# A change to a kernel

A Trainium2 kernel in raw Bass. Each change is traced through the code before it is run; then its result is given, and at the end why.

## The inputs

From the reference program:

~~~python
D_MODEL = 1024
BATCH = 1
SEQ = 512
DEPTH = 1
HEAD_DIM = 64
ATTN_HEADS = 8
ATTN_KV_HEADS = 2
ATTN_GROUP = ATTN_HEADS // ATTN_KV_HEADS
RET_HEADS = 8
ATTN_WIDTH = ATTN_HEADS * HEAD_DIM
KV_WIDTH = ATTN_KV_HEADS * HEAD_DIM
RET_WIDTH = RET_HEADS * HEAD_DIM
MIX_WIDTH = ATTN_WIDTH + RET_WIDTH
IN_PROJ = ATTN_WIDTH + 2 * KV_WIDTH + 4 * RET_WIDTH
WINDOW = 128
BLOCK = 128
RET_CHUNK = 128
ROPE_THETA = 10000.0
D_FF = -(-8 * D_MODEL // (3 * 256)) * 256
EPS = 1e-6
NEG_INF = -1e30
D_FF_2 = 2816
MLSTM_HEADS = 4
MLSTM_DQK = 128
MLSTM_DV = 256
MLSTM_CHUNK = 64
CONV_WIDTH = 4
FOX_HEADS = 16
FOX_DH = 64
FOX_BLOCK = 128
N_MOD = 9
MLSTM_QK = MLSTM_HEADS * MLSTM_DQK
MLSTM_V = MLSTM_HEADS * MLSTM_DV
FOX_W = FOX_HEADS * FOX_DH
MIX_SPLITS = (MLSTM_QK, MLSTM_QK, MLSTM_V, MLSTM_V, MLSTM_HEADS, MLSTM_HEADS, FOX_W, FOX_W, FOX_W, FOX_HEADS, D_MODEL, D_MODEL)
MIX_WIDTH_2 = 2 * MLSTM_QK + 2 * MLSTM_V + 2 * MLSTM_HEADS + 3 * FOX_W + FOX_HEADS + 2 * D_MODEL
def setup_inputs(seed=0):
    out = dict(first_inputs(seed))
    for name, value in second_inputs(seed + 1).items():
        if name != "x":
            out[name + "_2"] = value
    return out
def setup_inputs(seed=0):
    import zlib
    import numpy as np
    out = dict(_drawn_inputs(seed))
    spreads = {}
    factors = {'attn_norm_w': 2.814,
     'q_norm_w': 8.0,
     'k_norm_w': 8.0,
     'attn_sink': 8.0,
     'ret_norm_w': 6.735,
     'ffn_norm_w': 4.19,
     'b_ada_2': 4.579,
     'ffn1_norm_g_2': 8.0,
     'mix_norm_g_2': 8.0,
     'conv_b_2': 64.0,
     'mlstm_norm_g_2': 64.0,
     'fox_q_norm_g_2': 8.0,
     'fox_k_norm_g_2': 8.0,
     'ffn2_norm_g_2': 8.0,
     'conv_w_2': 8.0}
    for name, (base, spread) in spreads.items():
        noise = np.random.default_rng([zlib.crc32(name.encode()), seed]).standard_normal(out[name].shape)
        drawn = base * np.exp(spread * noise) if base else spread * noise
        out[name] = __import__('jax').numpy.asarray(drawn.astype(out[name].dtype))
    for name, factor in factors.items():
        out[name] = (out[name] * factor).astype(out[name].dtype)
    return out
~~~

## The kernel

This version passes the check below. Parts that the changes do not touch are left out, as marked.

~~~python
from contextlib import ExitStack
import numpy as np
import concourse.bass as bass
from concourse import mybir
F32 = mybir.dt.float32
F32R = mybir.dt.float32r
BF16 = mybir.dt.bfloat16
ALU = mybir.AluOpType
ACT = mybir.ActivationFunctionType
AX = mybir.AxisListType
P = 128
S = 512
D = 1024
KC = D // P
NB = S // P
DH = 64
FF = 2816
FC = FF // P
HALF = FC // 2
WC = KC * P
DC = HALF * P
EPS = 1e-6
NEG = -1e30
AH = 8
RH = 8
MH = 4
# ... lines 27 to 35 left out
SLAB = {}
TILE = {}
# ... lines 38 to 41 left out
    SLAB[_name], TILE[_name] = _n, _q
# ... lines 43 to 46 left out
for _name, _count in (("attn_norm", KC), ("ffn_norm", KC), ("ffn1_norm", KC), ("mix_norm", KC), ("ffn2_norm", KC),
                      ("q_norm", 1), ("k_norm", 1), ("ret_norm", RH // 2), ("sink", AH), ("decay_f", RH),
                      ("decay_b", RH), ("b_ada", NMOD * KC), ("b_gates", 1), ("b_mlstm", 6 * MH),
                      ("conv_w", 2 * MH * CONV), ("conv_b", 2 * MH), ("mlstm_norm", 2 * MH), ("b_fox", 24),
                      ("fox_q", FH // 2), ("fox_k", FH // 2), ("b_merge", 16), ("sel", MH), ("selp", FH // 2)):
    COL[_name] = _c
    _c += _count
# ... lines 54 to 60 stand in the diff
        def sb(name, shape, dt=F32, scope=ctx):
            return scope.enter_context(nc.sbuf_tensor(name, shape, dt))
        sems = {}
        def sem(name):
            if name not in sems:
                sems[name] = ctx.enter_context(nc.semaphore(name))
            return sems[name]
        def primed(count):
            return count + 1
        h = sb("h", [P, KC * S])
        xh = sb("xh", [P, KC, S], F32R)
        xl = sb("xl", [P, KC, S], F32R)
        raw = sb("raw", [P, 2, DC])
        whi = sb("whi", [P, 2, DC], F32R)
        wlo = sb("wlo", [P, 2, DC], F32R)
# ... lines 76 to 89 left out
        tmp = (sqn[:, 0, :], sqn[:, 1, :], ssum[:])
# ... lines 91 to 102 left out
        crow = sb("crow", [P, D], F32, ffs)
# ... lines 104 to 122 left out
        qall = sb("qall", [P, AH // 2, S], F32, abs_)
# ... lines 124 to 135 left out
        kf = sb("kf", [P, S], F32, abs_)
# ... lines 137 to 143 left out
        mls = ExitStack()
        ghi = sb("ghi", [P, KC * 96], F32R, mls)
        glo = sb("glo", [P, KC * 96], F32R, mls)
        zg = sb("zg", [96, S], F32, mls)
        zt = sb("zt", [96, S], F32, mls)
# ... lines 149 to 154 stand in the diff
        msm = sb("msm", [96, S], BF16, mls)
        arow = sb("arow", [MH, S], F32, mls)
        acol = sb("acol", [P, NB * MH], F32, mls)
        qz = sb("qz", [P, 2, S + CONV - 1], F32, mls)
# ... lines 159 to 205 left out
        QT = 1 + AH // 2
        def keys(b):
            return max(0, b - 1), min(NB - 1, b + 1)
        def halves(e):
            return slice(e * DH, e * DH + DH), slice(DH - e * DH, P - e * DH)
        def window(k):
            lo, hi = keys(k // 2)
# ... lines 213 to 224 stand in the diff
            return ("gates", 1) if r == 3 else ("mm_done", SLAB[FIRST[r]] + 2)
        block = ctx.enter_context(nc.Block())
        @block.sync
        def _(sp):
            for name in PRIMED:
                sp.sem_inc(sem(name), 1)
            def load(n, s, src, width):
                if not isinstance(n, int) or n >= 2:
                    sp.wait_ge(sem("w_lo"), primed(n - 1))
# ... lines 234 to 236 left out
            def load_wide(i, per, n0, k):
                n = n0 - downs_before(n0) + k
                src = w_in[n] if i is None else w_in[bass.ds(i * per + n, 1)].rearrange("a p n -> (a p) n")
# ... lines 240 to 269 left out
                    sp.dma_start(crow[:], c_in).then_inc(sem("c_in"), 16)
# ... lines 271 to 302 left out
        def _(pool):
            def low_loop(n0, count, width):
                with pool.Fori(0, count // 2) as i:
                    for s in range(2):
# ... lines 307 to 337 stand in the diff
        def _(pe):
            def slab(n, s, b, uses, ih, il, chunks, first=True, last=True, ready=None, part=None):
                lo, hi = part or (0, len(chunks))
                if lo == 0:
                    pe.wait_ge(sem("w_lo"), primed(n + 1))
                if lo == 0 and first:
# ... lines 344 to 353 stand in the diff
                        mm = nc.tensor.matmul(proj[b][:], w[:, s, W], v[:, k, :], start=first and j == 0 and a == 0,
                                              stop=last and j == len(chunks) - 1 and a == 2, skip_group_check=True)
                if hi == len(chunks):
                    mm.then_inc(sem("mm_done"), 1)
            def wide(name, i, per, s, ready=None, ih=xh, il=xl, part=None):
                slab(i * per + (SLAB[name] + s), s % 2, s % 2, i * (per // 2) + (TILE[name] + s) // 2, ih, il,
                     range(KC), ready=ready, part=part)
# ... lines 361 to 370 left out
                        pe.wait_ge(sem("z_lo"), primed(KC * r + k + 1))
# ... lines 372 to 389 left out
                pe.wait_ge(sem("w_lo"), primed(SLAB[FIRST[r]] + s + 1))
                unscaled(r, lambda k: whi[:, s, k * P:(k + 1) * P], lambda k: wlo[:, s, k * P:(k + 1) * P], dst, at, j, "mm_done")
            def down(run):
                with pe.Fori(0, KC // 2) as i:
                    for s in range(2):
                        for f in range(2):
                            n = i * 4 + (SLAB[f"down{run}"] + 2 * s + f)
                            slab(n, f, s, i + (TILE[f"down{run}"] + s) // 2, acth, actl,
                                 range(f * HALF, f * HALF + HALF), first=f == 0, last=f == 1,
                                 ready=("act_lo", run * FC))
# ... lines 400 to 444 left out
                        pe.wait_ge(sem("y_lo"), primed(t * 2 - 1))
# ... lines 446 to 454 left out
                pe.wait_ge(sem(f"evac{j}"), primed(t * 2 + (TILE["ret"] // 2 + 1)))
# ... lines 456 to 465 left out
            def ret_scores():
                for b in range(NB):
                    for e in range(2):
                        H, B = slice(e * DH, e * DH + DH), slice(b * P, (b + 1) * P)
# ... lines 470 to 481 left out
            def ret_inner(t):
                pe.wait_ge(sem("ret_decayed"), t * 2 + 2)
                for b in range(NB):
                    for e in range(2):
                        H, B = slice(e * DH, e * DH + DH), slice(b * P, (b + 1) * P)
                        nc.tensor.matmul(bank[4][H, B], rvtok[:, b, H], prob[:, e, B], start=b == 0, stop=False, skip_group_check=True)
            def ret_cross(t):
# ... lines 489 to 491 left out
                for c in range(NB):
                    for e in range(2):
                        H, C = slice(e * DH, e * DH + DH), slice(c * P, (c + 1) * P)
                        at = 1 + e * NB * DH + c
# ... lines 496 to 499 left out
                pe.wait_ge(sem("y_lo"), primed(t * 2 + 1))
                pe.wait_ge(sem("ret_sq"), t + 1)
                nc.tensor.matmul(bank[7][:], blk[:], rsq[:], start=True, stop=True).then_inc(sem("ret_ss"), 1)
            def mixing_step(t, more=True):
                for b in range(NB):
# ... lines 505 to 508 left out
                    if b == 1:
                        wide("ret", t, 4, 1, part=(0, 3))
# ... lines 511 to 518 stand in the diff
                        for j, lo, hi in RET_BESIDE[b]:
                            wide("ret", t, 4, j, part=(lo, hi))
# ... lines 521 to 525 left out
                pe.wait_ge(sem("evac0"), primed(t * 2 + (TILE["ret"] // 2 + 2)))
# ... lines 527 to 534 left out
            for p in range(N_ATT):
# ... lines 536 to 541 left out
                wide("att", 0, 2, p, part=(0, KC // 2))
                if p == 1:
                    pe.wait_ge(sem("const_ready"), 1)
                sums_and_turn(p - 1)
# ... lines 546 to 551 stand in the diff
                mixing_step(t)
            mixing_step(AH // 2 - 1, more=False)
            for s, lo, hi in ((0, 0, 2), (0, 2, KC - 1), (1, 0, KC // 2), (0, KC - 1, KC), (1, KC // 2, KC)):
                if (s, lo) == (0, 2):
                    ret_sum(AH // 2 - 1)
                wide("out", 0, 2, s, ready=("y_lo", 0), ih=yh, il=yl, part=(lo, hi))
            with pe.Fori(0, N_OUT // 2 - 1) as i:
                for s in range(2):
                    wide("out", i, 2, s + 2, ih=yh, il=yl)
# ... lines 561 to 567 stand in the diff
                for s in range(2, 4):
                    ff_slab(run, 0, s)
                with pe.Fori(0, FC // 2 - 1) as i:
# ... lines 571 to 578 left out
            unscaled(3, lambda k: ghi[:, k * 96:(k + 1) * 96], lambda k: glo[:, k * 96:(k + 1) * 96], bank[4][0:96, :], 2, 1, "gates",
                     rows=96)
# ... lines 581 to 594 left out
            def mlstm_head(hd):
                head = sel[:, bass.ds(hd, 1), :].rearrange("p a n -> p (a n)")
                for s in range(2, 5):
                    wide("mlstm", hd, 6, s)
                for j in range(2):
                    pe.wait_ge(sem(f"evac{j}"), primed(hd * 3 + (TILE["mlstm"] // 2 + 2)))
                    transpose_values(mvT[:, j, :], bank[2 + j], "m_turned")
                wide("mlstm", hd, 6, 5, part=(0, KC // 2))
                pe.wait_ge(sem("sel_ready"), MH)
                pe.wait_ge(sem("m_rows"), 6)
                nc.tensor.matmul(bank[4][:], head, msM[:], start=True, stop=True).then_inc(sem("m_bcast"), 1)
                nc.tensor.matmul(bank[5][:], head, msm[:], start=True, stop=True).then_inc(sem("m_bcast"), 1)
                for b in range(NB):
                    tr = nc.tensor.transpose(bank[6][:, b * MH:(b + 1) * MH], arow[:, b * P:(b + 1) * P], ident[0:MH, 0:MH])
                tr.then_inc(sem("m_acol"), 1)
                wide("mlstm", hd, 6, 5, part=(KC // 2, KC))
                pe.wait_ge(sem("m_qk"), primed(hd * 2 + 2))
                pe.wait_ge(sem("m_v"), hd * 2 + 2)
                mlstm_scores(hd, 0)
                mlstm_scores(hd, 1)
                pe.wait_ge(sem("m_acols"), hd + 1)
                for b in range(NB):
                    mlstm_values(hd, b)
                    if b + 2 < NB:
                        mlstm_scores(hd, b + 2)
                wide("mlstm", hd, 6, 6)
                wide("mlstm", hd, 6, 7, part=(0, 6))
                pe.wait_ge(sem("m_sq"), hd + 1)
# ... lines 623 to 629 stand in the diff
            def fox_scores(t, tt, b):
# ... lines 631 to 635 left out
                for e in range(2):
                    H = slice(e * DH, e * DH + DH)
                    nc.tensor.matmul(bank[2 + e][:, 0:W], fq[H, tt, b * P:W], fk[H, tt, 0:W], start=True, stop=False,
                                     skip_group_check=True)
                for e in range(2):
                    H = slice(e * DH, e * DH + DH)
# ... lines 642 to 653 left out
            def fox_values(t, b):
# ... lines 655 to 657 left out
                    pe.wait_ge(sem("yb_lo"), primed(t))
                for j in range(b + 1):
                    for e in range(2):
                        H = slice(e * DH, e * DH + DH)
# ... lines 662 to 720 left out
        def _(act):
            def split(i, per, n0, k, width):
                s = (n0 + k) % 2
                act.wait_ge(sem(f"raw_in{s}"), i * (8 * per) + ((n0 + k) // 2 * 16 + 16))
                if not isinstance(i, int) or i * per + n0 + k >= 2:
                    act.wait_ge(sem("mm_done"), i * per + (n0 + k - 1))
                nc.scalar.activation(whi[:, s, 0:width], raw[:, s, 0:width], ACT.Copy).then_inc(sem("w_hi"), 1)
# ... lines 728 to 753 left out
            def norm(r, shift=None, splits={}):
                act.wait_ge(sem("norm_sum"), primed(r + 1))
                inverse_root("norm", r, bank[6][:], rstd[:], D)
                for c in range(KC):
                    if c in splits:
                        split(0, 2, SLAB[FIRST[r]] + 2, splits[c], WC)
                    name, count = chunk_free(r, c)
                    act.wait_ge(sem("x_scaled"), KC * (r - 1) + c + 1)
                    act.wait_ge(sem(name), count)
                    if shift is None:
# ... lines 764 to 775 stand in the diff
                return c1("attn_norm", m)
            act.wait_ge(sem("cols_in"), 16)
            split(0, 2, 0, 0, WC)
# ... lines 779 to 817 left out
            def ret_query_decays(t):
                for d in range(2):
                    at = (t * 2 + d) * P
                    nc.scalar.activation(xi[:, at:at + P], rel[:, (2 + d) * P:(3 + d) * P], ACT.Exp,
                                         scale=lgp[:, d * 4 + t:d * 4 + t + 1]).then_inc(sem("ret_consts"), 1)
            def ret_key_decays():
                for d in range(2):
                    H = slice(d * DH, d * DH + DH)
# ... lines 826 to 900 left out
            def ff_step(run, i0):
                def step(i, ahead):
                    for jj in range(2):
# ... lines 904 to 908 left out
                        act.wait_ge(sem("evac1"), primed(i * 2 + (TILE[f"ff{run}"] // 2 + 2 * i0 + jj + 1)))
                        nc.scalar.activation(chunk(acth, j), aprod[:, jj, :], ACT.Copy).then_inc(sem("act_hi"), 1)
                return step
            def ff_first(run):
                n = SLAB[f"ff{run}"]
                act.wait_ge(sem("evac0"), primed(TILE[f"ff{run}"] // 2 + 1))
                if run > 0:
                    act.wait_ge(sem("z_bias"), (0, 1, 5)[run])
# ... lines 917 to 935 stand in the diff
                    act.preload_act_table_set("natural_log_exp_and_others")
# ... lines 937 to 942 left out
            norm(1, splits=FF_SPLITS)
            ff_steps(0, "down0")
            steps("down0", 4, N_DOWN // 4, down_step(2, "down0", scale_of(2)), "ff1")
# ... lines 946 to 952 stand in the diff
            nc.scalar.activation(zi[:], zt[64:64 + MH, :], ACT.Identity, bias=fb[64:64 + MH, 2:3]).then_inc(sem("gates_out"), 1)
            act.wait_ge(sem("g_abs"), 1)
# ... lines 955 to 965 stand in the diff
                nc.scalar.activation(qz[:, j, CONV - 1:], proj[j][:], ACT.Identity,
                                     bias=c1("b_mlstm", i * 6 + s)).then_inc(sem(f"evac{j}"), 1)
                split(i, 6, SLAB["mlstm"], s + 2, WC)
            def mlstm_weight(hd, b):
                act.wait_ge(sem("m_weighted"), primed(hd * NB + max(b - 1, 0)))
                a = acol[:, bass.ds(hd + b * MH, 1)]
# ... lines 972 to 978 stand in the diff
                    act.wait_ge(sem("m_turned"), primed(hd * 2))
# ... lines 980 to 985 stand in the diff
                    act.wait_ge(sem("m_values"), primed(hd * NB))
                    nc.scalar.activation(qk[:, j, :], cv[:, j, :], ACT.Silu).then_inc(sem("m_qk"), 1)
# ... lines 988 to 990 left out
                nc.scalar.activation(so[:, 0, :], proj[0][:], ACT.Identity,
                                     bias=c1("b_mlstm", hd * 6 + 4)).then_inc(sem("evac0"), 1)
# ... lines 993 to 1010 left out
                nc.scalar.activation(so[:, 1, :], proj[1][:], ACT.Identity,
                                     bias=c1("b_mlstm", hd * 6 + 5)).then_inc(sem("evac1"), 1)
# ... lines 1013 to 1033 left out
                for j in range(2):
                    act.wait_ge(sem("m_gated"), primed(hd * 2 + (j + 1)))
                    nc.scalar.activation(chunk(yah, hd * 2 + j), hn[:, j, :], ACT.Copy).then_inc(sem("m_yhi"), 1)
            def fox_tile(p, i, s, j, later=False):
                matmuls(i * 6 + (SLAB["fox"] + s + 1))
                act.wait_ge(sem("f_qk"), primed(p * 2))
                bias = c1("b_fox", i * 6 + s)
                nc.scalar.activation(fsq[:, j, :], proj[s % 2][:], ACT.Square, bias=bias)
                nc.scalar.activation(fraw[:, j, :], proj[s % 2][:], ACT.Identity, bias=bias).then_inc(sem(f"evac{s % 2}"), 1)
                if not later:
# ... lines 1044 to 1054 stand in the diff
                W = (k // 2 + 1) * P
                act.wait_ge(sem("negmax"), t * 8 + (UA + k + 1))
# ... lines 1057 to 1065 left out
            def fox_values(i, s):
                matmuls(i * 6 + (SLAB["fox"] + s + 1))
                nc.scalar.activation(fvraw[:], proj[s % 2][:], ACT.Identity,
                                     bias=c1("b_fox", i * 6 + s)).then_inc(sem(f"evac{s % 2}"), 1)
# ... lines 1070 to 1074 left out
            def merge_tile(j):
# ... lines 1076 to 1078 left out
                else:
                    nc.scalar.activation(sg[:, j // 2, :], proj[0][:], ACT.Identity,
                                         bias=c1("b_merge", j // 2)).then_inc(sem("evac0"), 1)
# ... lines 1082 to 1126 left out
            def merge_step(i, ahead):
                n = SLAB["merge"] + 4
                for j in range(2):
                    matmuls(i * 4 + (n + 2 * j + 1))
                    act.wait_ge(sem("evac1"), primed(i * 2 + (TILE["merge"] // 2 + j + 1)))
                    nc.scalar.activation(sg[:, j, :], proj[0][:], ACT.Sigmoid,
                                         bias=c1("b_merge", i * 2 + (j + 2))).then_inc(sem("evac0"), 1)
# ... lines 1134 to 1150 left out
        def _(dve):
# ... lines 1152 to 1162 left out
            def z_low(r, m, weight):
                dve.wait_ge(sem("z_hi"), m + (KC * r + 1))
                V.scalar_tensor_tensor(chunk(xl, m), chunk(h, m), weight(m), chunk(xh, m).bitcast(F32), ALU.mult,
                                       ALU.subtract).then_inc(sem("z_lo"), 1)
# ... lines 1167 to 1197 stand in the diff
            dve.wait_ge(sem("cols_in"), 16)
            for c in range(KC):
# ... lines 1200 to 1208 left out
            def att_scaled(p):
                matmuls(p + 1)
                if p == 0:
                    dve.wait_ge(sem("norm_rstd"), 1)
                if p > 1:
                    dve.wait_ge(sem("rope_raw"), p - 1)
                V.tensor_tensor(pT[:, p % 2, :] if p < QT else vraw[:], proj[p % 2][:], rstd[:], ALU.mult).then_inc(sem(f"evac{p % 2}"), 1)
# ... lines 1216 to 1227 left out
            def normed_rope(p, dst):
                for part in range(2):
                    rope_part(p, p % 2, 6, part)
                dve.wait_ge(sem("rope_part"), p * 2 + 2)
                V.tensor_tensor(rt[:, 0, :], rt[:, 0, :], rt[:, 1, :], ALU.add).then_inc(sem("rope_sum"), 1)
                dve.wait_ge(sem("rope_sum"), p + 1)
                dve.wait_ge(sem("rope_rstd"), p + 1)
                V.tensor_tensor(dst, rt[:, 0, :], rr[:], ALU.mult).then_inc(sem("rope_out"), 1)
# ... lines 1236 to 1264 left out
            def ret_decayed(t, e):
                dve.wait_ge(sem("ret_scores"), t * 2 + (e + 1))
                D = band[:, e * P:(e + 1) * P].unsqueeze(1).to_broadcast([P, NB, P])
# ... lines 1268 to 1295 left out
            def ret_decay_logs(t):
# ... lines 1297 to 1300 left out
                for e in range(2):
                    at = slice(e * NB * DH, (e + 1) * NB * DH)
                    V.tensor_scalar(gpat[:, at], rel[:, 4 * P + 2 + at.start:4 * P + 2 + at.stop], gam[:, bass.ds(t * 2 + e, 1)], None,
                                    ALU.mult).then_inc(sem("ret_g"), 1)
                for e in range(2):
# ... lines 1306 to 1316 stand in the diff
                V.tensor_tensor(chunk(yl, t * 2 + 1), ry[:], chunk(yh, t * 2 + 1).bitcast(F32),
                                ALU.subtract).then_inc(sem("y_lo"), 1)
            def mixing_step(t, more=True, tail=True):
                for b in range(NB):
                    if b > 0:
# ... lines 1322 to 1335 stand in the diff
                        ret_tile(t, 1)
                ret_queries(t)
# ... lines 1338 to 1345 left out
                V.tensor_tensor(chunk(yl, t * 2), bank[7][:], chunk(yh, t * 2).bitcast(F32), ALU.subtract).then_inc(sem("y_lo"), 1)
# ... lines 1347 to 1354 left out
            for e in range(2):
                H = slice(e * DH, e * DH + DH)
                V.tensor_copy(lgp[H, :].rearrange("p (d t) -> p d t", d=2), lg[H, :].rearrange("p (d t e) -> p d t e", d=2, e=2)[:, :, :, e]
                              ).then_inc(sem("lgp"), 1)
            for p in range(QT):
                if p == QT - 1:
# ... lines 1361 to 1372 stand in the diff
            dve.wait_ge(sem("rel_in"), 16)
            dve.wait_ge(sem("ret_consts"), 12)
            mixing_step(0, tail=False)
# ... lines 1376 to 1381 stand in the diff
                    return lambda m: c1("ffn_norm", m)
                return lambda m: scl[:, bass.ds(m + (r - 2) * KC, 1)] if not isinstance(m, int) else scl[:, m + (r - 2) * KC:m + (r - 2) * KC + 1]
            def add_tile(name, per, r, gate, i, s, last=False):
                m = i * 2 + s
                matmuls(i * (2 * per) + (SLAB[name] + per * (s + 1)))
                V.scalar_tensor_tensor(chunk(h, m), proj[s][:], gate(m), chunk(h, m), ALU.mult,
                                       ALU.add).then_inc(sem(f"evac{s}"), 1)
# ... lines 1389 to 1435 left out
            def ff_beside_ada(run, i, r0, i0):
                for jj in range(2):
                    if i0 or jj:
# ... lines 1439 to 1444 stand in the diff
            def modulations(r0, r1, v0, v1):
                at = slice(3 * r0 * KC, 3 * r1 * KC)
                V.tensor_tensor(modc[:, at], modc[:, at], col[:, COL["b_ada"] + at.start:COL["b_ada"] + at.stop],
                                ALU.add).then_inc(sem("mod"), 1)
# ... lines 1449 to 1456 left out
                for r in range(r0, r1):
                    sh = modc[:, 3 * r * KC:(3 * r + 1) * KC]
                    V.tensor_copy(shs[:, r, :, 0], sh).then_inc(sem("shift_hi"), 1)
                    dve.wait_ge(sem("shift_hi"), r + 1)
                    V.tensor_tensor(shs[:, r, :, 1], sh, shs[:, r, :, 0].bitcast(F32), ALU.subtract).then_inc(sem("shifts"), 1)
# ... lines 1462 to 1468 stand in the diff
            with dve.Fori(0, FC // 2 - ADA0) as i:
# ... lines 1470 to 1498 left out
            def gates_scaled():
# ... lines 1500 to 1504 left out
                V.tensor_tensor(fb[R, 2:3], fb[R, 2:3], c1("b_gates", rows=R), ALU.add).then_inc(sem("g_bias"), 1)
# ... lines 1506 to 1509 left out
            dve.wait_ge(sem("evac0"), primed(TILE["mlstm"] // 2 + 1))
            V.tensor_scalar(qz[:, 0, CONV - 1:], qz[:, 0, CONV - 1:], fb[:, 3:4], c1("b_mlstm"), ALU.add,
                            ALU.add).then_inc(sem("m_first"), 1)
# ... lines 1513 to 1518 stand in the diff
            V.scalar_tensor_tensor(lf[:], zg[0:48, :], 0.0, zt[0:48, :], ALU.min, ALU.subtract).then_inc(sem("log_f"), 1)
# ... lines 1520 to 1548 stand in the diff
                    dve.wait_ge(sem("m_qk"), primed(hd * 2))
                    cw = lambda tap: c1("conv_w", hd * (2 * CONV) + (j * CONV + tap))
                    V.tensor_scalar(cv[:, j, :], qz[:, j, 0:S], cw(0), c1("conv_b", hd * 2 + j), ALU.mult,
                                    ALU.add).then_inc(sem("m_tap"), 1)
                    for tap in range(1, CONV):
                        dve.wait_ge(sem("m_tap"), hd * (2 * (CONV - 1)) + (j * (CONV - 1) + tap))
                        V.scalar_tensor_tensor(cv[:, j, :], qz[:, j, tap:tap + S], cw(tap), cv[:, j, :], ALU.mult,
                                               ALU.add).then_inc(sem("m_tap" if tap < CONV - 1 else "m_conv"), 1)
            def mlstm_head(hd, more=True):
                dve.wait_ge(sem("m_nM"), hd + 1)
                for b in range(NB):
                    ins = V.tensor_tensor(nMd[:, b * P:(b + 1) * P], nM[:, b * P:(b + 1) * P], ge[:], ALU.add)
                ins.then_inc(sem("m_nMd"), 1)
                for b in range(NB):
                    W = S - b * P
                    dve.wait_ge(sem("m_D"), hd * NB + (b + 1))
                    dve.wait_ge(sem("m_scores"), hd * NB + (b + 1))
                    dve.wait_ge(sem("m_values"), primed(hd * NB + max(b - 1, 0)))
                    V.scalar_tensor_tensor(sT[:, b % 2, 0:W], bank[2 + b % 2][:, 0:W], DQK ** -0.5, Dm[:, b % 2, 0:W], ALU.mult,
                                           ALU.mult).then_inc(sem("m_weighted"), 1)
                dve.wait_ge(sem("m_values"), primed(hd * NB + NB))
                dve.wait_ge(sem("m_emm"), hd + 1)
                dve.wait_ge(sem("m_y"), primed(hd * 2))
                V.tensor_scalar(mxr[:, 0, :], bank[7][:], -1.0, None, ALU.mult).then_inc(sem("m_den"), 1)
                dve.wait_ge(sem("m_den"), hd * 4 + 1)
                V.tensor_tensor(mxr[:, 0, :], mxr[:, 0, :], bank[7][:], ALU.max).then_inc(sem("m_den"), 1)
                dve.wait_ge(sem("m_den"), hd * 4 + 2)
                V.tensor_tensor(mxr[:, 0, :], mxr[:, 0, :], emm[:], ALU.max).then_inc(sem("m_den"), 1)
                dve.wait_ge(sem("m_den"), hd * 4 + 3)
                V.reciprocal(mxr[:, 1, :], mxr[:, 0, :]).then_inc(sem("m_den"), 1)
                dve.wait_ge(sem("m_den"), hd * 4 + 4)
                for j in range(2):
                    V.tensor_tensor(hm[:, j, :], bank[5 + j][:], mxr[:, 1, :], ALU.mult).then_inc(sem("m_out"), 1)
                dve.wait_ge(sem("m_rstd"), hd + 1)
                for j in range(2):
                    V.scalar_tensor_tensor(hn[:, j, :], hm[:, j, :], c1("mlstm_norm", hd * 2 + j), hrs[:], ALU.mult,
                                           ALU.mult).then_inc(sem("m_normed"), 1)
                dve.wait_ge(sem("m_sig"), hd * 2 + 2)
                dve.wait_ge(sem("m_normed"), primed(hd * 2 + 2))
                for j in range(2):
                    V.tensor_tensor(hn[:, j, :], hn[:, j, :], so[:, j, :], ALU.mult).then_inc(sem("m_gated"), 1)
                if more:
                    convolve(hd + 1)
                for j in range(2):
                    dve.wait_ge(sem("m_yhi"), hd * 2 + (j + 1))
                    V.tensor_tensor(chunk(yal, hd * 2 + j), hn[:, j, :], chunk(yah, hd * 2 + j).bitcast(F32),
                                    ALU.subtract).then_inc(sem("m_y"), 1)
# ... lines 1596 to 1641 left out
                V.tensor_tensor(chunk(ybl, t), bank[7][:], chunk(ybh, t).bitcast(F32), ALU.subtract).then_inc(sem("yb_lo"), 1)
# ... lines 1643 to 1726 left out
    ret = [tile(w_in, slice(r0 + j * RW + t * P, r0 + j * RW + (t + 1) * P)) for t in range(RH // 2) for j in range(4)]
# ... lines 1728 to 1747 left out
    for at, c in gate_rows:
# ... lines 1749 to 1778 left out
~~~

## The check

Each version is built for the chip and then run in the instruction-level simulator with its race detector on. The run must end, and the outputs must be finite and agree with the reference within bounds. A version can fail by a data race, a semaphore race, a deadlock, NaN or inf, wrong values, a read of memory that it has not written, or a refusal by the build. The simulator fills memory that was never written with NaN and refuses most reads of bytes that still belong to an earlier tile.

## Change 1, to the kernel above

~~~diff
--- before.py
+++ after.py
@@ -54,7 +54,7 @@
 NCOL = _c
 PRIMED = ("act_lo", "ada_acc", "evac0", "evac1", "f_qk", "m_conv", "m_nMd", "m_out", "m_qk", "m_turned", "m_values",
           "m_weighted", "m_gated", "m_normed", "m_y", "mg", "mg_lo", "norm_sum", "probs_scaled", "rope_out", "row_split", "ssum",
-          "w_lo", "x_lo0", "x_lo1", "y_lo", "yb_lo", "z_lo")
+          "w_lo", "x_lo", "y_lo", "yb_lo", "z_lo")
 def build(nc, x_in, cols_in, const_in, rel_in, w_in, wd_in, ada_in, c_in, gates_in, out):
     ctx = ExitStack()
     with ctx:
@@ -149,6 +149,7 @@
         zi = sb("zi", [MH, S], F32, mls)
         zrow = sb("zrow", [48, S], F32, mls)
         lf = sb("lf", [48, S], F32, mls)
+        mf = sb("mf", [36, S], F32, mls)
         cs = sb("cs", [48, S], F32, mls)
         gsp = sb("gsp", [48, 3, S], BF16, mls)
         msM = sb("msM", [96, S], BF16, mls)
@@ -213,12 +214,6 @@
             return (hi - lo + 1) * P
         FIRST = {1: "ff0", 2: "ff1", 3: "mlstm", 4: "ff2"}
         NORM = (1, 2, 4)
-        POOL_LOW = (1, 3)
-        def lows_done(r, k):
-            if k in POOL_LOW:
-                return "x_lo1", primed((r - 1) * len(POOL_LOW) + POOL_LOW.index(k) + 1)
-            mine = [c for c in range(KC) if c not in POOL_LOW]
-            return "x_lo0", primed((r - 1) * len(mine) + mine.index(k) + 1)
         def chunk_free(r, c):
             if c < KC - 1:
                 return "z_used", (r - 1) * (KC - 1) + c + 1
@@ -307,31 +302,27 @@
                         pool.wait_ge(sem("w_hi"), i * 2 + (n0 + s + 1))
                         nc.gpsimd.tensor_tensor(wlo[:, s, 0:width], raw[:, s, 0:width], whi[:, s, 0:width].bitcast(F32),
                                                 ALU.subtract).then_inc(sem("w_lo"), 1)
-            def low(n, s):
-                pool.wait_ge(sem("w_hi"), n + 1)
-                nc.gpsimd.tensor_tensor(wlo[:, s, 0:WC], raw[:, s, 0:WC], whi[:, s, 0:WC].bitcast(F32),
-                                        ALU.subtract).then_inc(sem("w_lo"), 1)
-            def norm_low(r, c):
-                pool.wait_ge(sem("x_hi"), KC * (r - 1) + c + 1)
-                nc.gpsimd.tensor_tensor(xl[:, c, :], tmp[c % 3], xh[:, c, :].bitcast(F32), ALU.subtract).then_inc(sem("x_lo1"), 1)
-            def norm_lows(r):
-                n = SLAB[FIRST[r]] + 2
-                norm_low(r, 1)
-                low(n, 0)
-                norm_low(r, 3)
-                low(n + 1, 1)
+            def after_norm(r):
+                n = SLAB[FIRST[r]]
+                if r == 3:
+                    pool.wait_ge(sem("w_lo"), primed(n + 3))
+                    pool.wait_ge(sem("w_hi"), n + 4)
+                    nc.gpsimd.tensor_tensor(wlo[:, 1, 0:WC], raw[:, 1, 0:WC], whi[:, 1, 0:WC].bitcast(F32),
+                                            ALU.subtract).then_inc(sem("w_lo"), 1)
+                else:
+                    pool.wait_ge(sem("w_lo"), primed(n + 4))
             low_loop(0, SLAB["ff0"] + 2, WC)
-            norm_lows(1)
+            after_norm(1)
             low_loop(SLAB["ff0"] + 4, N_FF - 4, WC)
             low_loop(SLAB["down0"], N_DOWN, DC)
             low_loop(SLAB["ff1"], 2, WC)
-            norm_lows(2)
+            after_norm(2)
             low_loop(SLAB["ff1"] + 4, N_FF - 4, WC)
             low_loop(SLAB["down1"], N_DOWN, DC)
             low_loop(SLAB["mlstm"], 2, WC)
-            norm_lows(3)
+            after_norm(3)
             low_loop(SLAB["mlstm"] + 4, SLAB["ff2"] + 2 - SLAB["mlstm"] - 4, WC)
-            norm_lows(4)
+            after_norm(4)
             low_loop(SLAB["ff2"] + 4, N_FF - 4, WC)
             low_loop(SLAB["down2"], N_DOWN, DC)
         @block.tensor
@@ -344,10 +335,7 @@
                     pe.wait_ge(sem(f"evac{b}"), primed(uses))
                 for j in range(lo, hi):
                     k = chunks[j]
-                    if ready and ready[0] == "x_lo":
-                        name, count = lows_done(ready[1], k)
-                        pe.wait_ge(sem(name), count)
-                    elif ready:
+                    if ready:
                         pe.wait_ge(sem(ready[0]), primed(ready[1] + k + 1))
                     W = slice(j * P, j * P + P)
                     for a, (w, v) in enumerate(((whi, ih), (whi, il), (wlo, ih))):
@@ -511,8 +499,8 @@
                         ret_turn(t, 0)
                         wide("ret", t, 4, 1, part=(3, 6))
                     elif b == 0:
-                        wide("ret", t, 4, 0, part=(0, 4))
                         if t > 0:
+                            wide("ret", t, 4, 0, part=(0, 4))
                             ret_sum(t - 1)
                         wide("ret", t, 4, 0, part=(4, KC))
                     else:
@@ -546,6 +534,7 @@
                 if p == N_ATT - 1:
                     win_scores(0, 0)
                 wide("att", 0, 2, p, part=(KC // 2, KC))
+            wide("ret", 0, 4, 0, part=(0, 4))
             pe.wait_ge(sem("evac1"), primed(N_ATT // 2))
             transpose_values(vraw, bank[4], "vT")
             for t in range(AH // 2 - 1):
@@ -561,7 +550,7 @@
             def ff_slab(run, i, s):
                 n = SLAB[f"ff{run}"] + s
                 uses = (TILE[f"ff{run}"] + s) // 2 - (1 if s < 4 else 0)
-                slab(i * 4 + n, s % 2, s % 2, i * 2 + uses, xh, xl, range(KC), ready=("x_lo", NORM[run]) if s == 2 else None)
+                slab(i * 4 + n, s % 2, s % 2, i * 2 + uses, xh, xl, range(KC), ready=("x_lo", KC * (NORM[run] - 1)) if s == 2 else None)
             def ff_tiles(run):
                 for j in range(2):
                     unscaled_slab(NORM[run], j, bank[2 + j][:], 2 * j, j)
@@ -623,7 +612,7 @@
                 nc.tensor.matmul(bank[4][:], ones[:], hsq[:, 0, :], start=True, stop=False)
                 nc.tensor.matmul(bank[4][:], ones[:], hsq[:, 1, :], start=False, stop=True).then_inc(sem("m_ss"), 1)
                 wide("mlstm", hd, 6, 7, part=(6, KC))
-            slab(SLAB["mlstm"] + 1, 1, 1, (TILE["mlstm"] + 1) // 2, xh, xl, range(KC), ready=("x_lo", 3))
+            slab(SLAB["mlstm"] + 1, 1, 1, (TILE["mlstm"] + 1) // 2, xh, xl, range(KC), ready=("x_lo", KC * 2))
             with pe.Fori(0, MH) as hd:
                 mlstm_head(hd)
             UA = AH * NB
@@ -764,12 +753,7 @@
                         nc.scalar.activation(xh[:, c, :], tmp[c % 3], ACT.Copy).then_inc(sem("x_hi"), 1)
                         continue
                     sh = modc[:, shift * KC + c:shift * KC + c + 1]
-                    if c in POOL_LOW:
-                        nc.scalar.activation(tmp[c % 3], tmp[c % 3], ACT.Identity, bias=sh).then_inc(sem("x_shifted"), 1)
-                        act.wait_ge(sem("x_shifted"), (r - 2) * len(POOL_LOW) + POOL_LOW.index(c) + 1)
-                        nc.scalar.activation(xh[:, c, :], tmp[c % 3], ACT.Copy).then_inc(sem("x_hi"), 1)
-                    else:
-                        nc.scalar.activation(xh[:, c, :], tmp[c % 3], ACT.Identity, bias=sh).then_inc(sem("x_hi"), 1)
+                    nc.scalar.activation(xh[:, c, :], tmp[c % 3], ACT.Identity, bias=sh).then_inc(sem("x_hi"), 1)
             act.preload_act_table_set("natural_log_exp_and_others")
             act.wait_ge(sem("ones"), 1)
             def attn_weight(m):
@@ -917,19 +901,19 @@
                     nc.scalar.activation(gsil[:, 0, :], aprod[:, 1, :], ACT.Silu, bias=fb[:, 0:1]).then_inc(sem("ff_sil"), 1)
                 else:
                     nc.scalar.activation(gsil[:, 0, :], aprod[:, 1, :], ACT.Silu).then_inc(sem("ff_sil"), 1)
+                if run == 0:
+                    act.wait_ge(sem("c_in"), 16)
+                    nc.scalar.activation(crow[:], crow[:], ACT.Silu).then_inc(sem("c_silu"), 1)
                 act.wait_ge(sem("ff_first"), run + 1)
                 nc.scalar.activation(chunk(acth, 0), aprod[:, 0, :], ACT.Copy).then_inc(sem("act_hi"), 1)
                 matmuls(n + 3)
+                split(0, 4, n + 2, 2, WC)
                 nc.scalar.activation(gsil[:, 1, :], proj[0][:], ACT.Silu).then_inc(sem("evac0"), 1)
-                for k in range(2, 4):
-                    split(0, 4, n + 2, k, WC)
+                split(0, 4, n + 2, 3, WC)
                 act.wait_ge(sem("evac1"), primed(TILE[f"ff{run}"] // 2 + 2))
                 nc.scalar.activation(chunk(acth, 1), aprod[:, 1, :], ACT.Copy).then_inc(sem("act_hi"), 1)
             def ff_steps(run, after):
                 act.preload_act_table(ACT.Silu)
-                if run == 0:
-                    act.wait_ge(sem("c_in"), 16)
-                    nc.scalar.activation(crow[:], crow[:], ACT.Silu).then_inc(sem("c_silu"), 1)
                 ff_first(run)
                 steps(f"ff{run}", 4, FC // 2 - 1, ff_step(run, 1), after, i0=1)
                 if run < 2:
@@ -946,7 +930,7 @@
             norm(2, shift=0, splits=FF_SPLITS)
             ff_steps(1, "down1")
             steps("down1", 4, N_DOWN // 4, down_step(3, "down1", scale_of(3)), "mlstm")
-            norm(3, shift=3, splits={0: 0})
+            norm(3, shift=3, splits={2: 0})
             act.wait_ge(sem("g_scaled"), 1)
             act.wait_ge(sem("g_bias"), 1)
             nc.scalar.activation(zg[:], zt[:], ACT.Identity, bias=fb[0:96, 2:3]).then_inc(sem("gates_out"), 1)
@@ -955,11 +939,9 @@
             nc.scalar.activation(zt[0:48, :], zt[0:48, :], ACT.Exp, scale=-1.0).then_inc(sem("g_exp"), 1)
             act.wait_ge(sem("g_exp"), 1)
             nc.scalar.activation(zt[0:48, :], zt[0:48, :], ACT.Ln, bias=ones[0:48, 0:1]).then_inc(sem("g_ln"), 1)
-            def place_rows(which, dst, rows, done):
-                act.wait_ge(sem("row_split"), primed(3 * which + 3))
+            def place_rows(dst, at):
                 for j in range(3):
-                    n = rows.stop - rows.start
-                    nc.scalar.activation(dst[32 * j:32 * j + n, :], gsp[rows, j, :], ACT.Copy).then_inc(sem(done), 1)
+                    nc.scalar.activation(dst[32 * j:32 * j + MH, :], gsp[at:at + MH, j, :], ACT.Copy).then_inc(sem("m_rows"), 1)
             def conv_tile(hd, j, i, s):
                 matmuls(i * 6 + (SLAB["mlstm"] + s + 1))
                 act.wait_ge(sem("m_conv"), primed(hd * 2))
@@ -972,7 +954,7 @@
                 if b < NB - 1:
                     nc.scalar.activation(Dm[:, b % 2, P:S - b * P], nM[:, (b + 1) * P:S], ACT.Exp, bias=a)
                 nc.scalar.activation(Dm[:, b % 2, 0:P], nMd[:, b * P:(b + 1) * P], ACT.Exp, bias=a).then_inc(sem("m_D"), 1)
-            def mlstm_head(hd, more=True):
+            def mlstm_head(hd, more=True, first=False):
                 n = SLAB["mlstm"]
                 for j in range(2):
                     matmuls(hd * 6 + (n + j + 3))
@@ -980,6 +962,11 @@
                     nc.scalar.activation(mvT[:, j, :], proj[j][:], ACT.Identity,
                                          bias=c1("b_mlstm", hd * 6 + (j + 2))).then_inc(sem(f"evac{j}"), 1)
                     split(hd, 6, n, j + 4, WC)
+                if first:
+                    act.wait_ge(sem("rows_clear"), 3)
+                    act.wait_ge(sem("row_split"), primed(3))
+                    place_rows(msM, 0)
+                    place_rows(msm, 32)
                 act.preload_act_table(ACT.Silu)
                 for j in range(2):
                     act.wait_ge(sem("m_conv"), primed(hd * 2 + (j + 1)))
@@ -1044,11 +1031,9 @@
                     split(i, 6, SLAB["fox"], s + 2, WC)
             act.wait_ge(sem("pads"), 1)
             conv_tile(0, 1, 0, 1)
-            act.wait_ge(sem("rows_clear"), 3)
-            place_rows(0, msM, slice(0, MH), "m_rows")
-            place_rows(1, msm, slice(0, MH), "m_rows")
-            with act.Fori(0, MH - 1) as hd:
-                mlstm_head(hd)
+            mlstm_head(0, first=True)
+            with act.Fori(0, MH - 2) as i:
+                mlstm_head(i + 1)
             mlstm_head(MH - 1, more=False)
             UA = AH * NB
             def fox_exps(t, k):
@@ -1167,31 +1152,35 @@
             def norm(r, weight, shift=None, beside=None):
                 def scaled(c):
                     if c >= 3:
-                        name, count = lows_done(r, c - 3)
-                        dve.wait_ge(sem(name), count)
+                        dve.wait_ge(sem("x_lo"), primed(KC * (r - 1) + c - 2))
                     V.scalar_tensor_tensor(tmp[c % 3], chunk(h, c), weight(c), rstd[:], ALU.mult,
                                            ALU.mult).then_inc(sem("x_scaled"), 1)
                 def low(c):
                     dve.wait_ge(sem("x_hi"), KC * (r - 1) + c + 1)
                     sh = 0.0 if shift is None else modc[:, shift * KC + c:shift * KC + c + 1]
                     V.scalar_tensor_tensor(xl[:, c, :], tmp[c % 3], sh, xh[:, c, :].bitcast(F32), ALU.add,
-                                           ALU.subtract).then_inc(sem("x_lo0"), 1)
+                                           ALU.subtract).then_inc(sem("x_lo"), 1)
+                def weight_low(s):
+                    n = SLAB[FIRST[r]] + 2 + s
+                    dve.wait_ge(sem("w_lo"), primed(n))
+                    dve.wait_ge(sem("w_hi"), n + 1)
+                    V.tensor_tensor(wlo[:, s, 0:WC], raw[:, s, 0:WC], whi[:, s, 0:WC].bitcast(F32),
+                                    ALU.subtract).then_inc(sem("w_lo"), 1)
                 dve.wait_ge(sem("norm_rstd"), r + 1)
                 for c in range(3):
                     scaled(c)
-                low(0)
-                scaled(3)
-                scaled(4)
-                low(2)
-                scaled(5)
-                low(4)
-                if beside:
-                    beside()
-                scaled(6)
-                low(5)
-                scaled(7)
-                low(6)
-                low(7)
+                for c in range(KC):
+                    low(c)
+                    if c == 0 and r != 3:
+                        weight_low(0)
+                    if c == 3 and r == 3:
+                        beside()
+                    if c == 5 and r == 3:
+                        weight_low(0)
+                    if c + 3 < KC:
+                        scaled(c + 3)
+                if r != 3:
+                    weight_low(1)
             V.memset(epsc[:], EPS)
             V.memset(ones[:], 1.0).then_inc(sem("ones"), 1)
             clear_sum(0)
@@ -1306,11 +1295,12 @@
                     dve.wait_ge(sem("decay_log"), t * 4 + 2)
                     V.scalar_tensor_tensor(bands[e], rel[:, P:2 * P], lg[:, bass.ds(t * 2 + (RH + e), 1)], bands[e], ALU.mult,
                                            ALU.add).then_inc(sem("decay_log"), 1)
-            def ret_out(t):
+            def ret_gated(t):
                 dve.wait_ge(sem("ret_rstd"), t + 1)
                 V.tensor_tensor(ry[:], bank[4][:], rr[:], ALU.mult).then_inc(sem("ret_normed"), 1)
                 dve.wait_ge(sem("ret_normed"), t + 1)
                 V.scalar_tensor_tensor(ry[:], ry[:], c1("ret_norm", t), rsil[:], ALU.mult, ALU.mult).then_inc(sem("ret_y"), 1)
+            def ret_out(t):
                 dve.wait_ge(sem("ret_y"), t + 1)
                 V.tensor_copy(chunk(yh, t * 2 + 1), ry[:]).then_inc(sem("ret_y_hi"), 1)
                 dve.wait_ge(sem("ret_y_hi"), t + 1)
@@ -1322,14 +1312,16 @@
                         win_scale(t, 2 * b)
                         win_scale(t, 2 * b + 1)
                     if b == 1:
+                        if tail:
+                            ret_gated(t - 1)
                         ret_tile(t, 0)
                     if b + 1 < NB:
                         win_maxima(t, 2 * b + 2)
                         win_maxima(t, 2 * b + 3)
                     if b == 0:
                         ret_decay_logs(t)
-                        if tail:
-                            ret_out(t - 1)
+                    if b == 1 and tail:
+                        ret_out(t - 1)
                     if b == 2:
                         for part in range(3):
                             ret_rope(t, 0, part)
@@ -1361,12 +1353,10 @@
                     win_maxima(0, 0)
                     win_maxima(0, 1)
                     win_scale(0, 0)
+                normed_rope(p, qall[:, p - 1, :] if p else kf[:])
+                att_scaled(p + 1)
                 if p == QT - 1:
-                    att_scaled(p + 1)
                     win_scale(0, 1)
-                normed_rope(p, qall[:, p - 1, :] if p else kf[:])
-                if p < QT - 1:
-                    att_scaled(p + 1)
             V.memset(rst[:], 0.0).then_inc(sem("ret_pads"), 1)
             V.memset(qx[0:DH, :, 0:P], 0.0).then_inc(sem("ret_pads"), 1)
             V.memset(qx[DH:P, :, S - P:S], 0.0).then_inc(sem("ret_pads"), 1)
@@ -1376,6 +1366,7 @@
             with dve.Fori(0, AH // 2 - 2) as i:
                 mixing_step(i + 1)
             mixing_step(AH // 2 - 1, more=False)
+            ret_gated(AH // 2 - 1)
             ret_out(AH // 2 - 1)
             def scale_of(r):
                 if r == 1:
@@ -1439,6 +1430,8 @@
                         ff_product(run, i, i0, jj)
                     else:
                         ff_first(run)
+                        if run == 0:
+                            dve.wait_ge(sem("c_silu"), 1)
                     ada_part(i, r0, 2 * jj)
                     ff_low(run, i, i0, jj)
                     ada_part(i, r0, 2 * jj + 1)
@@ -1462,7 +1455,6 @@
                 dve.wait_ge(sem("mod_cols"), v1)
             add_tiles("out", 1, 1, lambda m: 1.0)
             norm(1, lambda c: c1("ffn_norm", c))
-            dve.wait_ge(sem("c_silu"), 1)
             ff_beside_ada(0, 0, 0, 0)
             with dve.Fori(0, ADA0 - 1) as i:
                 ff_beside_ada(0, i, 4, 1)
@@ -1513,6 +1505,7 @@
             dve.wait_ge(sem("gates_out"), 2)
             V.scalar_tensor_tensor(zt[0:48, :], zg[0:48, :], -1.0, zg[0:48, :], ALU.mult, ALU.max).then_inc(sem("g_abs"), 1)
             V.memset(zrow[:], 0.0).then_inc(sem("zeros"), 1)
+            V.memset(mf[:], 0.0)
             for t_ in (msM[:], msm[:], fsp[:].bitcast(F32)):
                 V.memset(t_, 0.0).then_inc(sem("rows_clear"), 1)
             dve.wait_ge(sem("g_ln"), 1)
@@ -1520,29 +1513,25 @@
             dve.wait_ge(sem("zeros"), 1)
             dve.wait_ge(sem("log_f"), 1)
             V.tensor_tensor_scan(cs[:], zrow[:], lf[:], 0.0, ALU.add, ALU.add).then_inc(sem("cum_f"), 1)
-            def split_rows(which, rows, src):
-                rest = [src, zt[rows, :], zg[rows, :]]
-                for j in range(3):
-                    V.tensor_copy(gsp[rows, j, :], rest[j]).then_inc(sem("row_split"), 1)
-                    if j < 2:
-                        dve.wait_ge(sem("row_split"), primed(3 * which + j + 1))
-                        V.tensor_tensor(rest[j + 1], rest[j], gsp[rows, j, :], ALU.subtract).then_inc(sem("row_rest"), 1)
-                        dve.wait_ge(sem("row_rest"), 2 * which + j + 1)
-            H4 = slice(0, MH)
+            H4, F4 = slice(0, MH), slice(32, 32 + MH)
             dve.wait_ge(sem("cum_f"), 1)
             V.tensor_tensor(arow[:], zi[:], cs[H4, :], ALU.subtract).then_inc(sem("arow"), 1)
             dve.wait_ge(sem("arow"), 1)
-            mrow, frow = lf[H4, :], zi[:]
-            V.tensor_tensor_scan(mrow, arow[:], arow[:], 0.0, ALU.max, ALU.max).then_inc(sem("mrow"), 1)
+            V.tensor_tensor_scan(mf[H4, :], arow[:], arow[:], 0.0, ALU.max, ALU.max).then_inc(sem("mrow"), 1)
             dve.wait_ge(sem("mrow"), 1)
-            split_rows(0, H4, mrow)
-            V.tensor_tensor(frow, cs[H4, :], mrow, ALU.add).then_inc(sem("frow"), 1)
+            V.tensor_tensor(mf[F4, :], cs[H4, :], mf[H4, :], ALU.add).then_inc(sem("frow"), 1)
+            dve.wait_ge(sem("frow"), 1)
+            R36 = slice(0, 32 + MH)
+            rest = [mf[R36, :], zt[R36, :], zg[R36, :]]
+            for j in range(3):
+                V.tensor_copy(gsp[R36, j, :], rest[j]).then_inc(sem("row_split"), 1)
+                if j < 2:
+                    dve.wait_ge(sem("row_split"), primed(j + 1))
+                    V.tensor_tensor(rest[j + 1], rest[j], gsp[R36, j, :], ALU.subtract).then_inc(sem("row_rest"), 1)
+                    dve.wait_ge(sem("row_rest"), j + 1)
             for g in range(MH):
                 V.tensor_scalar(sel[:, g, :], ones[0:96, :], c1("sel", g, rows=slice(0, 96)), None,
                                 ALU.mult).then_inc(sem("sel_ready"), 1)
-            dve.wait_ge(sem("frow"), 1)
-            dve.wait_ge(sem("m_rows"), 3)
-            split_rows(1, H4, frow)
             def convolve(hd):
                 for j in range(2):
                     dve.wait_ge(sem(f"evac{j}"), primed(hd * 3 + (TILE["mlstm"] // 2 + 1)))
~~~

### Trace

1. The hunks in order.
- PRIMED: `x_lo0`/`x_lo1` become `x_lo`.
- SBUF: `mf` [36,S] F32 is new.
- `POOL_LOW` and `lows_done` go.
- Pool: `norm_lows` becomes `after_norm`, which touches `w_lo`, `w_hi` and wlo slot 1.
- PE slab: one `x_lo` wait. ret tile 0 of t=0, chunks 0-3, moves ahead of the vT transposes.
- `ff_slab` and mlstm slab 1 take new ready counts.
- ACT: the shift writes xh directly. The `crow` Silu moves into `ff_first`. A split moves ahead of an evacuation. Splits for r=3 become {2:0}. `place_rows` is rewritten and moved into head 0, and the head loop is re-cut.
- DVE: norm reordered with `weight_low`; `ret_out` cut into `ret_gated` and `ret_out`; rope and `att_scaled` swapped; `c_silu` wait moved; row split done once over 36 rows.

2. Do the x_lo counts agree? Each norm makes eight `low(c)` increments, r=1..4. `ff_slab` waits `primed(KC*(NORM[run]-1)+k+1)`. For r=1, k=0 that is 2 (prime plus one), and for r=4, k=7 it is 33 (1+32). The mlstm slab with `KC*2` waits 18..25. All increments come from DVE in order, so each value names one low.

3. Is tmp reused too soon? `scaled(3)` waits `primed(KC*(r-1)+1)`, which is `low(0)` done. `scaled(7)` waits for five lows, the last being `low(4)`, and 4%3 = 7%3 = 1. `low` waits `x_hi`, so ACT's read of the tmp buffer is over too. In the loop `low(c)` precedes `scaled(c+3)`, so DVE never waits for a later instruction of its own. Value: xh = round(tmp+sh) and xl = (tmp+sh)-xh with tmp left unshifted, which is consistent with dropping `x_shifted`.

4. Apart from SP's prime, `w_lo` now has two incrementing engines. Can a wait be met by the wrong one? For ff0 let n=SLAB. Pool's loop makes n+2 increments. `weight_low(0)` waits `primed(n+2)`, then `w_hi` n+3. `weight_low(1)` waits `primed(n+3)` and `w_hi` n+4. Pool then waits `primed(n+4)` before resuming at slab n+4. For r=3, DVE makes increment n+3, Pool waits `primed(n+3)` and makes n+4 itself, and the next loop starts at `SLAB["mlstm"] + 4`. The sequence is totally ordered. Overwriting wlo slot s is behind `w_hi`, and ACT's split had waited `mm_done` for the slot's previous slab.

5. Can `weight_low(0)` deadlock? It stands after `low(0)` and before `scaled(3)`, so ACT must reach its split with only three chunks scaled. ACT issues the split before waiting `x_scaled` for that chunk, so a key up to 3 is fine. The value of FF_SPLITS is in unshown lines, so this is left open. For r=3 the key is 2 and the DVE use is after `low(5)`. The split there needs `mm_done` SLAB+1, the unscaled first slab, which does not depend on the norm. `beside()` follows `low(3)` with chunks 0..5 scaled, the same scaled set as before.

6. mlstm rows. Who writes `mf` first? `V.memset(mf[:], 0.0)` has no increment. DVE later issues the `log_f` instruction and waits for `log_f`; VectorE is strict FIFO, so that completion covers the memset before the scan writes rows 0-3. `mrow` is waited before rows 32-35 are written, `frow` before `mf[R36]` is read. Rows 4-31 hold zeros, so nothing unwritten is read.
Operands of `V.tensor_tensor(mf[F4, :], cs[H4, :], mf[H4, :], ALU.add)`: both SBUF inputs start in quadrant 0; only the output starts at 32. The Trainium skill's vector page puts the hazard on inputs in different quadrants, and that is absent. The later inputs all start at 0.

7. Are zt and zg free as scratch over rows 0-35? ACT's Ln into zt is behind `g_ln`. DVE's read of zg and zt for lf is behind `log_f`. zi came from zt rows 64-67, disjoint. The remainders wait `row_rest` 1 and 2, and the copies wait `row_split` 2 for j=0 and 3 for j=1. Total `row_split` is 1+3=4, and ACT waits `primed(3)`=4. ACT places gsp rows 0-3 in msM and 32-35 in msm at 0/32/64: six `m_rows`, and PE waits 6. The memsets of both are behind `rows_clear` 3. The removed `m_rows` 3 wait protected a gsp rewrite that no longer exists here. Users of gsp in unshown lines cannot be judged.

8. Does moving `place_rows` into head 0 cause a cycle? ACT first needs slabs n+2 and n+3. PE gives those before its `m_rows` wait, and the first half of slab 5 needs only the split of k=5 that ACT has already issued. DVE's row work needs only ACT's earlier gates work. Heads run 0, then i+1 for i=0,1, then 3: four heads, each once.

9. `crow`: ACT waits `c_in`, does Silu, and only then waits `ff_first`. DVE does `ff_first(run)`, then waits `c_silu`, then `ada_part`. Neither engine waits backwards, and DVE cannot read crow before the Silu.
ACT's moved split for slab n+4 waits `mm_done` n+3, just met by `matmuls(n + 3)`. Its load needs `w_lo` primed(n+3), given by `weight_low(0)`. The split for n+5 needs slab n+3, whose wlo is `weight_low(1)`, which DVE does before `ff_first`.

10. Attention start. `normed_rope(p)` now precedes `att_scaled(p+1)`. Its statistics come from PE's `sums_and_turn(p)` in trip p+1, after the first half of att p+1. That half writes bank (p+1)%2, freed by `att_scaled(p-1)`. For p=4 the half needs tile 3 evacuated, done in DVE trip 2. No cycle in the printed lines. The early ret tile needs `evac0` for tiles 0, 2, 4, and tile 4 is evacuated in DVE trip 3. `mixing_step(0)` then issues only chunks 4-7, so each of the eight is issued once. ACT's order around `win_scale(0,1)` is unshown.

11. Retention. `ret_gated(t-1)` reads bank 4 before `ret_tile(t,0)`. `ret_turn(t, 0)`, the next to overwrite bank 4, first waits `evac0` from `ret_tile(t,0)`, which DVE issues later. The `y_lo` order stays window t-1, ret t-1, window t: at t=1 the counts are 1, 2, 3, and the last pair is closed by `ret_gated(3)`, `ret_out(3)`. `ret_out` waits `ret_y` t+1, incremented by `ret_gated`.

12. Space: `mf` adds 2,048 bytes per partition; the total cannot be formed from the printed lines.

13. Weighing: no printed line yields a certain fault. The riskiest new access is DVE's shared write of wlo and `w_lo`, closed by `dve.wait_ge(sem("w_lo"), primed(n))` and Pool's `primed(n + 4)`. The remaining doubts are a deadlock through the unseen FF_SPLITS and the space for `mf`. The forecast is a pass.

Verdict before the run: it passes the check (chance of passing: 80 in 100).

### Result

The version passed the check. It also gave the right result on a Trainium2 chip.

## Why change 1 passed

A near version failed with a semaphore race:

~~~text
SemaphoreRace: DVE (I-8444) increments semaphore 122:w_lo from 153 to 154 and is not ordered after SP (I-9553)'s wait for it >= 153, which can be met by Pool (I-594) (incremented it to 153) and also by this update: on hardware the wait may pass after either.
~~~

From that version to this one:

~~~diff
--- before.py
+++ after.py
@@ -1163,4 +1163,5 @@
                 def weight_low(s):
                     n = SLAB[FIRST[r]] + 2 + s
+                    dve.wait_ge(sem("w_lo"), primed(n))
                     dve.wait_ge(sem("w_hi"), n + 1)
                     V.tensor_tensor(wlo[:, s, 0:WC], raw[:, s, 0:WC], whi[:, s, 0:WC].bitcast(F32),
~~~

The fragile place is `w_lo`, which Pool and DVE both increment after this change. SP's `sp.wait_ge(sem("w_lo"), primed(n - 1))` takes a single count to mean that the earlier slab's low part is done. That holds only if the increments arrive in slab order.

`dve.wait_ge(sem("w_lo"), primed(n))` in `weight_low` keeps that order. The near version lacks the line, and `w_hi` alone held DVE back. That count shows ACT's split of the slab, not that Pool has finished the previous slab's low part.

In its message DVE takes `w_lo` from 153 to 154, so local `n` is 152. The missing wait would have required `primed(152)` = 153, which is Pool's increment. Without it, DVE's update could also have met SP's wait for 153. By the code, SP could then reload `raw` while Pool's subtraction was still reading it (likely; not run).

Pool's side is closed by `pool.wait_ge(sem("w_lo"), primed(n + 4))`, or for r = 3 by `primed(n + 3)`. The deciding rule comes from the message: a wait must not be satisfiable by an alternative increment that is ordered neither after the wait nor after the increments it counts. The version passed the check and gave the right result on the chip.

The trace in hindsight. Step 4 decided it: its counts, `primed(n+2)` to `primed(n+4)` with n = SLAB, recount correctly. It did not follow SP's wait, which is the one the near version broke.

Step 2, "All increments come from DVE", is false: SP primes `x_lo` once, as the step's own counts assume.

Step 7, "The remainders wait `row_rest` 1 and 2, and the copies wait `row_split` 2", has them swapped: the subtractions wait `row_split` 2 and 3, and the following copies come after `row_rest` 1 and 2.

Steps 5, 7, 10 and 12 left FF_SPLITS, other users of `gsp`, ACT's order and the space total open. The pass shows no deadlock, reported race or refusal there in this version.

To carry over. When part of a counted sequence moves to a second engine, check that each engine, before incrementing, waits for the other's last count or is ordered after the waits on that count. Then check every waiter on that semaphore, including the DMA queue that reuses the buffer.
